# A change to a kernel

A Trainium2 kernel in raw Bass. Each change is traced through the code before it is run; then its result is given, and at the end why.

## The inputs

From the reference program:

~~~python
D_MODEL = 1024
BATCH = 1
SEQ = 512
DEPTH = 1
MEM_LEN = 256
HEAD_DIM = 64
ATTN_WIDTH = D_MODEL // 2
N_Q_HEADS = ATTN_WIDTH // HEAD_DIM
N_KV_HEADS = N_Q_HEADS // 4
Q_PER_KV = N_Q_HEADS // N_KV_HEADS
WINDOW = 128
BLOCK = 128
CONV_CH = D_MODEL // 4
CONV_WIDTH = 31
MEM_WIDTH = D_MODEL // 4
N_MEM_HEADS = MEM_WIDTH // HEAD_DIM
MIX_WIDTH = ATTN_WIDTH + CONV_CH + MEM_WIDTH
ROPE_THETA = 500000.0
ROPE_DIM = HEAD_DIM // 4
D_FF = 256 * math.ceil(8 * D_MODEL / 3 / 256)
EPS = 1e-6
Q_COLS = N_Q_HEADS * HEAD_DIM
KV_COLS = N_KV_HEADS * HEAD_DIM
GLU_COLS = 2 * CONV_CH
MQ_COLS = N_MEM_HEADS * HEAD_DIM
IN_COLS = Q_COLS + 2 * KV_COLS + GLU_COLS + MQ_COLS
SPLITS = [Q_COLS, Q_COLS + KV_COLS, Q_COLS + 2 * KV_COLS, Q_COLS + 2 * KV_COLS + GLU_COLS]
DEPTH_2 = 2
N_MIXERS = 2
N_HEADS = 16
N_KV_HEADS_2 = 4
GROUP = N_HEADS // N_KV_HEADS_2
IDX_HEADS = 8
IDX_DIM = 64
TOPK_MAX = 256
Q_BLOCK = 128
ROPE_THETA_2 = 10000.0
CONV_WIDTH_2 = 3
NORM_EPS = 1e-6
def setup_inputs(seed=0):
    out = dict(first_inputs(seed))
    for name, value in second_inputs(seed + 1).items():
        if name != "x":
            out[name + "_2"] = value
    return out
def setup_inputs(seed=0):
    import zlib
    import numpy as np
    out = dict(_drawn_inputs(seed))
    spreads = {}
    factors = {'g_q': 7.972,
     'g_k': 7.877,
     'sinks': 64.0,
     'b_dw': 3.859,
     'g_conv_ln': 2.918,
     'b_conv_ln': 8.0,
     'g_mem': 8.0,
     'g_mq': 8.0,
     'g_mk': 8.0,
     'norm1_g_2': 4.602,
     'norm2_g_2': 7.299,
     'attn_q_norm_g_2': 8.0,
     'attn_k_norm_g_2': 8.0,
     'idx_k_ln_g_2': 8.0,
     'idx_k_ln_b_2': 8.0}
    for name, (base, spread) in spreads.items():
        noise = np.random.default_rng([zlib.crc32(name.encode()), seed]).standard_normal(out[name].shape)
        drawn = base * np.exp(spread * noise) if base else spread * noise
        out[name] = __import__('jax').numpy.asarray(drawn.astype(out[name].dtype))
    for name, factor in factors.items():
        out[name] = (out[name] * factor).astype(out[name].dtype)
    return out
~~~

## The kernel

This version passes the check below. Parts that the changes do not touch are left out, as marked.

~~~python
from contextlib import ExitStack
import math
import numpy as np
import concourse.bass as bass
from concourse import mybir
ALU = mybir.AluOpType
ACT = mybir.ActivationFunctionType
F32 = mybir.dt.float32
F32R = mybir.dt.float32r
BF16 = mybir.dt.bfloat16
I32 = mybir.dt.int32
AX_X = mybir.AxisListType.X
P = 128
T = 512
# ... lines 15 to 19 left out
TT = T // P
MT = M // P
HD = 64
# ... lines 23 to 31 left out
ADA_PER_FFN = 8
# ... lines 33 to 60 left out
class Marks:
    def __init__(self, sem, keys):
        self.sem, self.keys, self.given = sem, list(keys), 0
        self.value = {k: n + 1 for n, k in enumerate(self.keys)}
        assert len(self.value) == len(self.keys)
    def at(self, key):
        assert self.keys[self.given] == key, (key, self.keys[self.given])
        self.given += 1
        return self.sem
def build(nc, A, out):
    ctx = ExitStack()
    with ctx:
        def sem(name):
            return ctx.enter_context(nc.semaphore(name))
# ... lines 75 to 86 left out
        ps = ctx.enter_context(nc.psum_tensor("ps", [P, 8 * T], F32))
# ... lines 88 to 115 left out
        ones = keep("ones", P)
# ... lines 117 to 121 left out
        tiny = keep("tiny", 2)
# ... lines 123 to 129 left out
        qstd = keep("qstd", 8 * 8)
# ... lines 131 to 137 left out
        def bank(n):
            return ps[:, n * T:(n + 1) * T]
# ... lines 140 to 151 left out
        TILES_A = ["g0", "a0", "kA", "g1", "a1", "vA", "qA0", "qA1", "qA2", "qA3", "mq0", "mq1",
                   "mk0", "mk1", "mv0", "mv1"]
        TILES_B = ["ki", "wi", "qi0", "qi1", "qi2", "qi3", "vB0", "vB1", "kB0", "kB1"] + [f"qB{t}" for t in range(8)]
        first_job, at = {}, 0
        for stage, count in (("ffn0", UP_JOBS + DOWN_JOBS), ("mixA", len(TILES_A)), ("outA", KC),
                             ("ffn1", UP_JOBS + DOWN_JOBS), ("mixB", len(TILES_B)), ("outB", KC),
                             ("ffn2", UP_JOBS + DOWN_JOBS), ("mixC", 3 * KC), ("outC", KC),
                             ("ffn3", UP_JOBS + DOWN_JOBS)):
# ... lines 160 to 234 left out
        HEADS = [t for t in TILES_A + TILES_B if has_norm(t) or has_rope(t)]
        NORMS = [t for t in HEADS if has_norm(t) and not is_query(t)]
        SQUARES = [t for t in HEADS if has_norm(t)]
# ... lines 238 to 247 left out
        RINGED = [t for t in HEADS if has_rope(t) and t[0] == "q"]
        h_sq = Marks(sem("h_sq"), SQUARES)
        sq_read = Marks(sem("sq_read"), SQUARES)
# ... lines 251 to 253 left out
        h_rstd = Marks(sem("h_rstd"), NORMS)
# ... lines 255 to 260 left out
        def ring_of(t):
            mine = [u for u in RINGED if (u in TILES_A) == (t in TILES_A)]
            return mine, mine.index(t)
        def before_in_ring(t):
            mine, n = ring_of(t)
# ... lines 266 to 281 left out
        def norm_columns(t, which):
            n = [u for u in NORMS if (u in TILES_A) == (t in TILES_A)].index(t)
            hr, count = (hrA if t in TILES_A else hrB), (2 * MT if t[:2] == "mk" else 2 * TT)
            return hr[:, which * 64 + n * 8:which * 64 + n * 8 + count]
        evac = Marks(sem("evac"), [t for t in TILES_A + TILES_B if is_token_major(t) or t == "ki" or t[0] == "g"])
        TURNED = [t for t in TILES_A + TILES_B if is_token_major(t)]
        v_turned = Marks(sem("v_turned"), TURNED)
        v_done = Marks(sem("v_done"), TURNED)
        def tile_bank(t):
            if t in TILES_B:
                return bank(TILES_B.index(t) % 4)
            m = TILES_A.index(t)
            return bank({0: 0, 1: 1, 2: 3, 3: 5}.get(m, (m + 1) % 2))
        def turn_bank(t):
            return bank(6) if t in TILES_A else tile_bank(t)
# ... lines 297 to 303 left out
        QUERIES = [t for t in TILES_A if is_query(t)], [t for t in TILES_B if is_query(t)]
# ... lines 305 to 311 left out
        def group_of(pair):
            return GROUPS[PAIRS.index(pair) // 2]
        def first_pair(group):
            return PAIRS[2 * GROUPS.index(group)]
# ... lines 316 to 322 left out
        def scores_of(pair, n):
            s = 2 * (PAIRS.index(pair) % 2)
            return ps[:, s * T:(s + 2) * T].rearrange("p (h k) -> p h k", h=2)[:, :, 0:n]
        def small2(what, pair):
            at = 4 * what + 2 * (PAIRS.index(pair) % 2)
            return small[:, at:at + 2]
        def small4(what, group):
            at = 16 + 16 * what + 4 * (GROUPS.index(group) % 4)
# ... lines 331 to 347 left out
        def low_by_pool(group):
            return group[0] == "b" and first_pair(group)[2] < TT - 1
        def kept_turned(group):
            at = (GROUPS.index(group) % 2) * T
# ... lines 352 to 357 left out
        IDX = [(b, h) for b in range(1, TT) for h in range(8)]
        i_score = Marks(sem("i_score"), IDX)
        i_relu = Marks(sem("i_relu"), IDX)
        i_sum = Marks(sem("i_sum"), IDX)
        TOPS = []
        for b in range(1, TT):
# ... lines 364 to 373 stand in the diff
            at = 4 * (m - 6) + 2 * part - 2
            return IDX[max(at, 0):at + 2] if 0 <= at < len(IDX) else []
        def index_step(m):
            return index_slot(m, 0) + index_slot(m, 1)
# ... lines 378 to 380 left out
        d_misc = Marks(sem("d_misc"),
                       ["g0_scaled", "a0_scaled", "onesA", "ident16A", "mask16A", "mem_rstd"] +
                       [("mem", k) for k in range(KC)] +
                       ["qinvA", "qscA", "qnsA", "ctr0", "ctr1", "conv_sqs", "conv_rstd", "conv_n0", "conv_n1", "geff0", "geff1", "shift3", "ki_scaled", "wi_scaled", "onesB", "ident16B", "mask16B", "ki_ctr", "ki_g",
                        "qinvB", "qscB", "qnsB", "shift4", "geff2", "geff3", "shift5", "c_scaled", "z_scaled", "shift6"])
        a_misc = Marks(sem("a_misc"),
                       ["sink8", ("tabA", "sin"), ("tabA", "abs"), ("tabA", "cos"), "mem_std", "mem_hi", "stdA",
                        "conv_sq0", "conv_sq1", "conv_std", "conv_y0", "conv_y1",
                        ("tabB", "sin"), ("tabB", "abs"), ("tabB", "cos"), "stdB"])
        shift_acc = Marks(sem("shift_acc"), [(n, q, k) for n in SHIFTED for q in range(2) for k in range(KC)])
# ... lines 391 to 396 stand in the diff
        def turned_and_kept(pair, pT, width):
            n, at = keys_of(pair), 2 * (PAIRS.index(pair) % 2) * width
            if pair[0] == "dsa":
                return (pT[:, at:at + 2 * width].rearrange("p (h k) -> p h k", h=2)[:, :, 0:n],
# ... lines 401 to 403 left out
        def after(eng, marks, key):
            eng.wait_ge(marks.sem, marks.value[key])
# ... lines 406 to 410 left out
        def _(sp):
# ... lines 412 to 415 left out
            def tile_of(w, n):
                return A[w][bass.ds(n, 1), :, :].rearrange("a p n -> (a p) n")
            def up_tile(n, i, s):
                load(first_job[f"ffn{n}"] + s, i, 4, tile_of(f"{('gate', 'up')[s % 2]}{n}", i * 2 + s // 2))
            def ffn(n):
# ... lines 421 to 427 left out
                with sp.Fori(0, KC) as j:
                    for s in range(4):
                        load(J + UP_JOBS + s, j, 4,
                             A[f"down{n}"][bass.ds(j, 1), :, DOWN_CUTS[s] * P:DOWN_CUTS[s + 1] * P]
                             .rearrange("a p n -> (a p) n"))
            def project(stage, count):
                J = first_job[stage]
                with sp.Fori(0, count // 4) as i:
                    for s in range(4):
                        load(J + s, i, 4, tile_of(WEIGHTS[stage], i * 4 + s))
            sp.dma_start(cols[:, :], A["cols"]).then_inc(consts_in, 16)
            for k in range(KC):
                if k < 2:
                    up_tile(0, 0, k)
                sp.dma_start(chunk(x, k), A["x"][k]).then_inc(x_in[k], 16)
# ... lines 443 to 445 left out
            sp.dma_start(identity[:, :], A["mats"][:, 0:P]).then_inc(identity_in, 16)
            def swap_halves(t):
                if t in TILES_A:
                    sp.wait_ge(swaps_cleared, 1)
                if t in RINGED:
# ... lines 451 to 453 left out
                    if t == "qB7":
                        after(sp, i_sum, IDX[-1])
# ... lines 456 to 459 left out
                half = 8 if t in TILES_A else HD // 2
                for head in range(0, P, HD):
                    for to, of in ((head, head + half), (head + half, head)):
                        sp.dma_start(turned(t)[to:to + half, :], straight(t)[of:of + half, :]).then_inc(rot_sem(t)[0], 16)
            def mixer(tiles, mix, last, weights):
                J = first_job[mix]
                for j in range(len(tiles) + KC):
                    if j < len(tiles):
# ... lines 468 to 470 left out
                        load(J + j, 0, 4, A[weights][j, :, 0:width])
                    else:
                        load(J + j, 0, 4, A[WEIGHTS[last]][j - len(tiles)])
                    due = [t for t in tiles if has_rope(t) and j == tiles.index(t) + {"q": 7, "k": 10 if t == "ki" else 9}[t[0]]]
# ... lines 475 to 489 left out
        def _(pool):
# ... lines 491 to 504 left out
            def ada_steps(n):
                first, last = n * ADA_PER_FFN, (n + 1) * ADA_PER_FFN - 1
# ... lines 507 to 522 left out
            def tables(which, positions, freq, turn):
# ... lines 524 to 526 left out
                pool.dma_start(tab_one.bitcast(I32), A[positions]).then_inc(pos_in, 16)
# ... lines 528 to 553 left out
            pool.dma_start(memx[:, :], A["mem"]).then_inc(stage_in, 16)
            pool.dma_start(matsA[:, :], A["mats"]).then_inc(stage_in, 16)
# ... lines 556 to 559 left out
            for j in range(LEAD, len(TILES_A) + KC):
                split(first_job["mixA"] + j)
                if j == 5:
                    pool.wait_ge(stage_in, 32)
                    pool.tensor_tensor(qA[:, :], memx[:, :], memx[:, :], ALU.mult).then_inc(g_misc.at("mem_sq"), 1)
# ... lines 565 to 573 left out
            def turned_lows():
                for group in GROUPS:
                    if low_by_pool(group):
# ... lines 577 to 579 left out
                        kept = kept_turned(group).rearrange("p (k t) -> p k t", k=2)
                        pool.tensor_tensor(to, kept, f32(high), ALU.subtract).then_inc(g_low.at(group), 1)
# ... lines 582 to 587 left out
            pool.dma_start(matsB[:, :], A["mats"]).then_inc(stage_in, 16)
# ... lines 589 to 603 left out
        def _(pe):
# ... lines 605 to 635 left out
            def first_two(js, n, pairs=1):
                hi, lo = raw_halves(n)
                if n in SHIFTED:
# ... lines 639 to 643 left out
                    mm.then_inc(p_misc.at(f"shift{n}"), 1)
                for pair in range(pairs):
                    last = pair == pairs - 1
# ... lines 647 to 712 left out
            def out_chunk(stage, k, hi, lo, ready, first=False, last=False):
# ... lines 714 to 717 left out
                for s in range(2):
                    mm = product(None, bank(s), [(weights(J + s, k), (hi[k], lo[k]))], first, last)
                    if last:
# ... lines 721 to 728 left out
            def freed(tiles, m):
                if m < 4:
                    return
                t = tiles[m - 4] if tiles is TILES_B else tiles[{4: 1, 5: 0}.get(m, m - 2)]
                if is_token_major(t):
                    after(pe, v_done if tiles is TILES_B else evac, t)
                elif t == "ki" or t[0] == "g":
                    after(pe, evac, t)
                elif t[0] == "a":
                    after(pe, glu_done, t)
                elif is_query(t) or t[:2] == "qi":
# ... lines 740 to 765 left out
            def turn_tile(tiles, m):
                t = tiles[m]
                after(pe, evac, t)
                if tiles is TILES_A and t != "vA":
                    after(pe, v_done, "vA" if t == "mv0" else "mv0")
                source = features_of(t)
                rows, blocks = (8 if t == "wi" else P), (MT if t[:2] == "mv" else TT)
                for q in range(blocks):
                    mm = pe.transpose(turn_bank(t)[:, q * rows:(q + 1) * rows], source[:, q * P:(q + 1) * P],
                                      identity[0:rows, 0:rows])
                mm.then_inc(v_turned.at(t), 1)
            def head_sum(t, mats):
# ... lines 778 to 788 stand in the diff
                        mm = pe.matmul(bank(4 if t[1] == "B" else 7)[:, at:at + 2],
                                       hs[:, (n % 2) * T + b * P:(n % 2) * T + (b + 1) * P], mats[:, P:2 * P:HD],
                                       start=True, stop=True)
                    mm.then_inc(sq_read.at(t), 1)
                    return
                if h_std.value[t] > 1:
                    after(pe, h_std, h_std.keys[h_std.value[t] - 2])
                at = 64 + 8 * (h_std.value[t] - 1)
                for b in range(MT if t[:2] == "mk" else TT):
                    mm = pe.matmul(bank(4)[:, at + 2 * b:at + 2 * b + 2],
                                   hs[:, (n % 2) * T + b * P:(n % 2) * T + (b + 1) * P], mats[:, P:2 * P:HD],
                                   start=True, stop=True)
                mm.then_inc(sq_read.at(t), 1)
            def head_spread(t):
                after(pe, h_rstd, t)
                if t == "kA":
                    after(pe, evac, "g1")
                if t == "mk0":
                    after(pe, d_misc, ("mem", KC - 1))
                elif h_normed.value[t] > 1:
                    after(pe, h_normed, h_normed.keys[h_normed.value[t] - 2])
                rstd = norm_columns(t, 1)
                for b in range(MT if t[:2] == "mk" else TT):
                    for half in range(2):
                        mm = pe.matmul(bank(5)[half * HD:(half + 1) * HD, b * P:(b + 1) * P],
                                       rstd[:, 2 * b + half:2 * b + half + 1].to_broadcast([P, HD]), identity[:, :],
                                       start=True, stop=True)
                mm.then_inc(h_spread.at(t), 1)
            def attention(pairs, score, turn, values, sums, std, beside_exp):
                for u in range(len(pairs) + 5):
                    if u == 2:
                        after(pe, a_misc, std)
# ... lines 821 to 831 left out
            def pair_score(pair, q_of, k_of, ident, mask):
                X, n = PAIRS.index(pair), keys_of(pair)
# ... lines 834 to 836 left out
                for half in range(2):
                    rows = slice(half * HD, (half + 1) * HD)
# ... lines 839 to 849 left out
            def pair_turn(pair, p, width, mats):
                X, n = PAIRS.index(pair), keys_of(pair)
                if X >= 1:
                    kept_before(PAIRS[X - 1])
                for half, to in enumerate(turned_places(pair)):
                    after(pe, u_exp, pair + (half,))
                    at = (2 * (X % 2) + half) * width
                    for c in range(n // P):
                        mm = pe.transpose(to[:, c * P:(c + 1) * P], p[:, at + c * P:at + (c + 1) * P], mats[:, 0:P])
# ... lines 859 to 861 left out
            def pair_values(pair, pT, width, values_of):
                X, n = PAIRS.index(pair), keys_of(pair)
                group = group_of(pair)
                G = GROUPS.index(group)
# ... lines 866 to 877 left out
            def group_turn(group):
                G = GROUPS.index(group)
                osb, mats = (osbA, matsA) if group[0] == "a" else (osbB, matsB)
# ... lines 881 to 883 left out
                elif G >= 1:
                    after(pe, g_lo, GROUPS[G - 1])
                for c in range(2):
                    at = (2 * (G % 2) + c) * P
                    mm = pe.transpose(bank(7)[:, c * P:(c + 1) * P], osb[:, at:at + P], mats[:, 0:P])
# ... lines 889 to 895 left out
            def betweenA(m, part):
                if part == 0 and m >= 2 and TILES_A[m - 2] in h_normed.value:
                    head_spread(TILES_A[m - 2])
                if part == 0 and is_token_major(TILES_A[m - 1]):
                    turn_tile(TILES_A, m - 1)
                if part == 0 and has_norm(TILES_A[m - 1]):
                    head_sum(TILES_A[m - 1], matsA)
                if part == 0 and m == 6:
                    after(pe, g_misc, "mem_sum")
                    for q in range(MT):
                        mm = pe.matmul(bank(7)[:, 64 + q:65 + q], qA[:, q * P:(q + 1) * P], ones[:, 0:1],
                                       start=True, stop=True)
                    mm.then_inc(p_misc.at("mem_total"), 1)
                if part == 1 and m == 7:
# ... lines 910 to 914 left out
                    mm.then_inc(p_misc.at("mem_spread"), 1)
            for m in range(2, len(TILES_A)):
                tile_job(TILES_A, "mixA", m, 1, betweenA)
            betweenA(len(TILES_A), 0)
            def sumsA(u):
                if u == LATE_TAPS + 2:
                    after(pe, d_conv, (CONV_A - 1, 1))
# ... lines 922 to 934 stand in the diff
                    for b in range(TT):
                        mm = pe.matmul(bank(5)[:, b * P:(b + 1) * P],
                                       hrA[:, 64 + 32 + b:64 + 32 + b + 1].to_broadcast([P, P]), identity[:, :],
                                       start=True, stop=True)
                    mm.then_inc(p_misc.at("conv_spread"), 1)
                    for k in range(1, 4):
                        out_chunk("outA", k, oA_hi, oA_lo, ("a", 2 * k + 1))
            def scoreA(pair):
                kind, j, b = pair
                if PAIRS_A.index(pair) == 1:
                    after(pe, d_conv, (LEAVES_BANK[1], 1))
                if b == 0 and kind == "win":
                    after(pe, h_roped, f"qA{j}")
# ... lines 948 to 951 left out
                if kind == "win":
                    n, lo = (P, 0) if b == 0 else (2 * P, (b - 1) * P)
                    pair_score(pair, lambda rows: qA[rows, j * T + b * P:j * T + (b + 1) * P],
# ... lines 955 to 971 left out
            out_chunk("outA", 5, oA_hi, oA_lo, "c1", last=True)
# ... lines 973 to 976 left out
            def index_pair(pair):
                I = IDX.index(pair[0])
# ... lines 979 to 982 left out
                after_nth(pe, i_relu, I - 1)
                for half, (b, h) in enumerate(pair):
                    n = (b + 1) * P
                    rows = slice(half * HD, (half + 1) * HD)
                    pe.matmul(bank(6 + half)[:, 0:n], qi[rows, (h // 2) * T + b * P:(h // 2) * T + (b + 1) * P],
                              ki[rows, 0:n], start=True, stop=True).then_inc(i_score.at((b, h)), 1)
            def betweenB(m, part):
                if part == 0 and m == 5:
                    head_spread("ki")
                if part == 0 and TILES_B[m - 2] in h_normed.value and m > 4:
                    head_spread(TILES_B[m - 2])
                if part == 0 and m == 3:
                    after(pe, evac, "ki")
                    pe.matmul(bank(6), matsB[:, P:2 * P], kraw[:, :], start=True, stop=True)\
                        .then_inc(p_misc.at("ki_total"), 1)
# ... lines 998 to 1051 left out
        def _(act):
# ... lines 1053 to 1068 left out
            def norm(n, shift):
# ... lines 1070 to 1081 left out
                for k in range(KC):
# ... lines 1083 to 1087 left out
                    act.activation(chunk(h_hi, k), chunk(tmp, k % (2 if n == 0 else 3)), ACT.Identity, bias=shift[:, k:k + 1])\
# ... lines 1089 to 1092 left out
            def tables(which, sign):
                after(act, g_misc, (which, "clamp"))
                act.activation(tab_sin, tab_one, ACT.Sin, scale=sign).then_inc(a_misc.at((which, "sin")), 1)
                act.activation(tab_two, tab_one, ACT.Abs).then_inc(a_misc.at((which, "abs")), 1)
                after(act, a_misc, (which, "abs"))
                act.activation(tab_cos, tab_two, ACT.Sin, bias=tiny[:, 1:2], scale=-1.0)\
                    .then_inc(a_misc.at((which, "cos")), 1)
            def ffn(n, shift, next_gain=None):
                norm(2 * n, shift)
                J = first_job[f"ffn{n}"]
                def up(i, first=False):
                    for s in range(4):
# ... lines 1105 to 1107 left out
                        elif not (first and s == 0):
# ... lines 1109 to 1113 left out
                        elif first and s % 2 == 0 and u < RAW_PAIRS.get(2 * n, 0):
# ... lines 1115 to 1117 left out
                            else:
                                act.activation(chunk(tmp, u), chunk(tmp, u), ACT.Silu, bias=shift_out(2 * n, 0))\
                                    .then_inc(silu_done, 1)
                        elif s % 2 == 0:
# ... lines 1122 to 1128 left out
                def down(i, last):
                    for s in range(8):
                        if not (last and s >= 8 - LEAD):
# ... lines 1132 to 1155 left out
                        raw_high(i * 4 + s, next_gain, r)
            def exp_table():
                act.activation(token_std[:, 0:1], flat[:, 0:1], ACT.Exp)
            def head_square(t, hs, src=None):
# ... lines 1160 to 1167 stand in the diff
                act.activation(dest, tile_bank(t), ACT.Copy, scale=gain).then_inc(h_scaled.at(t), 1)
            def head_gain(t, gain, dest):
                if t == "kB0":
                    after(act, v_turned, "vB1")
                W = M if t[:2] == "mk" else T
                act.activation(dest, tile_bank(t)[:, 0:W], ACT.Copy, scale=gain).then_inc(h_gained.at(t), 1)
            def keep_tile(t, m, dest, scale=1.0):
                after(act, v_turned, t)
                of = turn_bank(t)[:, 0:{"mv": M, "wi": TT * 8}.get(t[:2], T)]
                if t != "wi":
                    of = of.rearrange("p (h d) -> p h d", d=HD)
                act.activation(dest, of, ACT.Copy, scale=scale).then_inc(v_done.at(t), 1)
# ... lines 1180 to 1187 stand in the diff
                std = norm_columns(t, 0)
                at = 64 + 8 * (h_std.value[t] - 1)
                act.activation(std, bank(4)[:, at:at + std.shape[-1]], ACT.Sqrt, bias=tiny[:, 0:1], scale=1.0 / HD)\
                    .then_inc(h_std.at(t), 1)
            def exp_pair(pair, p, width, qsc):
                X, n = PAIRS.index(pair), keys_of(pair)
# ... lines 1194 to 1196 left out
                for half in range(2):
                    at = (2 * (X % 2) + half) * width
                    act.activation(p[:, at:at + n], scores_of(pair, n)[:, half, :], ACT.Exp,
                                   bias=small2(1, pair)[:, half:half + 1], scale=qsc[:, q + half:q + half + 1])\
                        .then_inc(u_exp.at(pair + (half,)), 1)
            def keep_turned(pair, pT, width):
                X, n = PAIRS.index(pair), keys_of(pair)
# ... lines 1204 to 1206 left out
            def sink_exp(group):
                after(act, s_shift, PAIRS[2 * GROUPS.index(group) + 1])
                act.activation(small4(0, group), small4(0, group), ACT.Exp).then_inc(s_exp.at(group), 1)
            def group_high(group):
# ... lines 1211 to 1213 left out
                if low_by_pool(group):
                    if group == ("b", 0):
                        after(act, h_roped, "qB7")
                    before = [g for g in GROUPS[:GROUPS.index(group)] if low_by_pool(g)]
# ... lines 1218 to 1233 left out
            act.activation(sink8[:, :], col("sinks", 0, 8), ACT.Copy).then_inc(a_misc.at("sink8"), 1)
# ... lines 1235 to 1251 left out
            head_square("kA", hsA)
            after(act, d_misc, "g0_scaled")
            act.activation(sig[:, :], sig[:, :], ACT.Sigmoid).then_inc(evac.at("g0"), 1)
            for m in range(2, len(TILES_A) + 1):
                t = TILES_A[m - 1]
                act.wait_ge(job_done, J + m + RING)
                if has_norm(t) and t != "kA":
                    head_square(t, hsA)
                if is_query(t):
                    head_scale(t, col("g_q" if t[0] == "q" else "g_mq"), straight(t) if t[0] == "q" else chunk(mq, int(t[2])))
                elif t == "kA":
                    head_gain(t, col("g_k"), straight(t))
                elif t[:2] == "mk":
                    head_gain(t, col("g_mk"), chunk(mk, int(t[2]), M))
                elif t in ("vA", "mv0", "mv1"):
# ... lines 1267 to 1270 left out
                    act.activation(features_of(t), tile_bank(t)[:, 0:T if t == "vA" else M], ACT.Copy)\
                        .then_inc(evac.at(t), 1)
                elif t == "g1":
                    after(act, glu_done, "a0")
# ... lines 1275 to 1280 stand in the diff
                    keep_tile(t, m - 1, values_place(vA, 0, 2 * TT))
                if t[:2] == "mv":
                    keep_tile(t, m - 1, values_place(mv, int(t[2]) * 2 * MT, 2 * MT))
                if m == 6:
                    after(act, p_misc, "mem_total")
                    act.activation(hrA[:, 40:40 + MT], bank(7)[:, 64:64 + MT], ACT.Sqrt, bias=tiny[:, 0:1], scale=1.0 / D)\
                        .then_inc(a_misc.at("mem_std"), 1)
                if m == 9:
                    after(act, d_misc, ("mem", KC - 1))
                    act.activation(mh_hi[:, :], memx[:, :], ACT.Copy).then_inc(a_misc.at("mem_hi"), 1)
                if m == 13:
                    query_std("A", 8 * len(QUERIES[0]))
            def conv_part(u):
                if u in (LATE_TAPS + 5, LATE_TAPS + 6):
                    for c in [u - LATE_TAPS - 5]:
                        after(act, d_misc, f"ctr{c}")
                        act.activation(chunk(hsA, c), chunk(conv, c), ACT.Square).then_inc(a_misc.at(f"conv_sq{c}"), 1)
                if u == 25:
                    after(act, p_misc, "conv_var")
                    act.activation(hrA[:, 32:32 + TT], bank(5)[:, 0:TT], ACT.Sqrt, bias=tiny[:, 0:1], scale=1.0 / (2 * P))\
                        .then_inc(a_misc.at("conv_std"), 1)
                if u == 26:
                    for c in range(2):
                        after(act, d_misc, f"conv_n{c}")
                        act.activation(chunk(conv, c), chunk(conv, c), ACT.Silu, bias=col("cln_b", c))\
                            .then_inc(a_misc.at(f"conv_y{c}"), 1)
                if u == 27:
                    for c in range(2):
                        after(act, a_misc, f"conv_y{c}")
# ... lines 1310 to 1318 left out
            act.activation(kraw[:, :], kraw[:, :], ACT.Identity, bias=shift_out(3, 0)).then_inc(evac.at("ki"), 1)
            lead(J + 1)
            for m in range(2, len(TILES_B) + 1):
                t = TILES_B[m - 1]
                act.wait_ge(job_done, J + m + RING)
                if has_norm(t):
                    head_square(t, hsB)
                if t[:2] in ("qB", "qi"):
                    head_scale(t, col("g_q2") if t[:2] == "qB" else 1.0, straight(t))
                elif t[:2] == "kB":
                    head_gain(t, col("g_k2"), straight(t))
                elif t == "wi":
                    after(act, d_misc, "wi_scaled")
                    act.activation(features_of(t), features_of(t), ACT.Identity, bias=shift_out(3, 1)[0:8, :])\
                        .then_inc(evac.at(t), 1)
                else:
# ... lines 1335 to 1340 stand in the diff
                if m == 3:
                    keep_tile("wi", 1, wi[:, :], WI_SCALE)
                if t[:2] == "vB":
                    keep_tile(t, m - 1, values_place(vB, int(t[2]) * 2 * TT, 2 * TT))
                if m == 4:
                    head_std("ki")
                if t in h_std.value:
                    head_std(t)
                for b, h in index_step(m):
                    n = (b + 1) * P
                    I = IDX.index((b, h))
                    after(act, i_score, (b, h))
                    after_nth(act, i_sum, I - 2)
                    act.activation(relu[:, (I % 2) * T:(I % 2) * T + n], bank(6 + I % 2)[:, 0:n], ACT.Relu)\
                        .then_inc(i_relu.at((b, h)), 1)
            query_std("B", 8 * len(QUERIES[1]))
# ... lines 1357 to 1362 left out
            for i in range(2):
                for q in range(12):
# ... lines 1365 to 1367 left out
                    if (i, q) == (0, 0):
                        after(act, d_misc, "c_scaled")
                        act.activation(chunk(c_sb, 0), chunk(c_sb, 0), ACT.Identity, bias=shift_out(5, 0)).then_inc(c_done, 1)
                    elif role == 0:
# ... lines 1372 to 1380 left out
        def _(dve):
# ... lines 1382 to 1597 left out
            def narrow(which, mats, ident, mask):
                at = MATS["mask"][0]
                dve.tensor_copy(ident[:, :], mats[:, 0:P]).then_inc(d_misc.at("ident16" + which), 1)
                dve.tensor_copy(mask[:, :], mats[:, at:at + 2 * P]).then_inc(d_misc.at("mask16" + which), 1)
            def head_rstd(t):
                after(dve, h_std, t)
                dve.reciprocal(norm_columns(t, 1), norm_columns(t, 0)).then_inc(h_rstd.at(t), 1)
# ... lines 1605 to 1624 left out
            def query_inverse(which, count, qsc, qns):
                after(dve, a_misc, "std" + which)
                dve.reciprocal(qinv[:, 0:count], qstd[:, 0:count]).then_inc(d_misc.at("qinv" + which), 1)
                after(dve, d_misc, "qinv" + which)
                dve.tensor_scalar(qsc[:, 0:count], qinv[:, 0:count], SCALE, None, ALU.mult)\
                    .then_inc(d_misc.at("qsc" + which), 1)
                dve.tensor_scalar(qns[:, 0:count], qinv[:, 0:count], -SCALE, None, ALU.mult)\
                    .then_inc(d_misc.at("qns" + which), 1)
# ... lines 1633 to 1664 left out
            def group_norm(group, osb):
# ... lines 1666 to 1675 left out
                else:
                    dve.reciprocal(inverse, out_[:, :, HD:HV].rearrange("p u d -> p (u d)")).then_inc(o_inv.at(group), 1)
                after(dve, o_inv, group)
                after_nth(dve, o_turned, G - 2)
                dve.tensor_tensor(osb[:, (G % 2) * 2 * P:(G % 2 + 1) * 2 * P].rearrange("p (u d) -> p u d", d=HD),
                                  out_[:, :, 0:HD], inverse.unsqueeze(2).to_broadcast([P, 4, HD]), ALU.mult)\
# ... lines 1682 to 1696 left out
            dve.memset(ones[:, :], 1.0).then_inc(job_done, RING)
            dve.memset(tiny[:, 0:1], EPS).then_inc(w_lo_done, RING)
            dve.memset(tiny[:, 1:2], math.pi / 2).then_inc(hid_done, 2)
# ... lines 1700 to 1741 left out
            for m in range(2, len(TILES_A) + 1):
                t = TILES_A[m - 1]
                if t == "a0":
# ... lines 1745 to 1750 left out
                    ones_beside(vA, 2 * TT)
                    ones_beside(mv, 4 * MT).then_inc(d_misc.at("onesA"), 1)
                if t == "a1":
                    after(dve, evac, "g1")
# ... lines 1755 to 1762 stand in the diff
                    after(dve, a_misc, "mem_std")
                    dve.reciprocal(hrA[:, 64 + 40:64 + 40 + MT], hrA[:, 40:40 + MT]).then_inc(d_misc.at("mem_rstd"), 1)
                for step, c in taps[done:done + TAPS_AT.get(m, 0)]:
                    conv_tap(step, c)
                done += TAPS_AT.get(m, 0)
                if ropes_at(TILES_A, m) == ["kA"]:
                    after(dve, a_misc, ("tabA", "cos"))
                for r in ropes_at(TILES_A, m):
                    head_rope(r, ropA, kA[:, :] if r == "kA" else chunk(qA, int(r[2])))
                if m == 8:
                    after(dve, p_misc, "mem_spread")
# ... lines 1774 to 1776 left out
                n = TILES_A[m - 2]
                if n in h_normed.value:
                    head_norm(n, straight(n) if n == "kA" else chunk(mk, int(n[2]), M))
                if m == 14:
                    query_inverse("A", 8 * len(QUERIES[0]), qscA, qnsA)
            def conv_part(u):
                if 1 <= u <= LATE_TAPS:
                    conv_tap(CONV_A - LATE_TAPS - 1 + u, 1)
                if u in (LATE_TAPS + 4, LATE_TAPS + 5):
                    after(dve, p_misc, "conv_total")
                    for c in [u - LATE_TAPS - 4]:
                        dve.scalar_tensor_tensor(chunk(conv, c), bank(5), -1.0 / (2 * P), chunk(conv, c), ALU.mult,
                                                 ALU.add).then_inc(d_misc.at(f"ctr{c}"), 1)
                if u == LATE_TAPS + 7:
                    after(dve, a_misc, "conv_sq1")
                    dve.tensor_tensor(chunk(hsA, 0), chunk(hsA, 0), chunk(hsA, 1), ALU.add).then_inc(d_misc.at("conv_sqs"), 1)
                if u == 26:
                    after(dve, a_misc, "conv_std")
                    dve.reciprocal(hrA[:, 64 + 32:64 + 32 + TT], hrA[:, 32:32 + TT]).then_inc(d_misc.at("conv_rstd"), 1)
                    after(dve, p_misc, "conv_spread")
# ... lines 1797 to 1804 left out
            after(dve, a_misc, "sink8")
# ... lines 1806 to 1814 left out
            def index_sum(b, h):
                n = (b + 1) * P
                I = IDX.index((b, h))
# ... lines 1818 to 1820 left out
                after(dve, i_relu, (b, h))
# ... lines 1822 to 1842 left out
            ones_beside(vB, 4 * TT).then_inc(d_misc.at("onesB"), 1)
            narrow("B", matsB, ident16B, mask16B)
            done = 0
            for m in range(2, len(TILES_B) + 1):
                if m == 2:
                    after(dve, p_misc, "ki_total")
                    dve.scalar_tensor_tensor(kraw[:, :], bank(6), -1.0 / HD, kraw[:, :], ALU.mult, ALU.add)\
                        .then_inc(d_misc.at("ki_ctr"), 1)
                n = "ki" if m == 4 else TILES_B[m - 2]
                if n in h_rstd.value and m > 4:
                    head_rstd(n)
                if m == 4:
                    after(dve, a_misc, ("tabB", "cos"))
# ... lines 1856 to 1858 left out
                if m == 4:
                    head_rstd("ki")
                for part in range(2):
                    rounds = TOPS_AT.get(m, (0, 0))[part]
                    for b, r in ROUND_LIST[done:done + rounds]:
                        take_top(b, r)
                    done += rounds
                    for b, h in index_slot(m, part):
                        index_sum(b, h)
                if n in h_normed.value and m > 3:
                    head_norm(n, straight(n))
# ... lines 1870 to 1876 stand in the diff
            project("outB", 4, modc[:, 2 * KC:3 * KC], geff[:, KC:2 * KC])
            ffn(2, geff[:, KC:2 * KC], modc[:, 3 * KC:4 * KC], modc[:, 5 * KC:6 * KC], geff[:, 2 * KC:3 * KC])
            norm(5, geff[:, 2 * KC:3 * KC], modc[:, 6 * KC:7 * KC])
            for l in range(2):
                dve.memset(zc[:, l * (PAD_B + T):l * (PAD_B + T) + PAD_B], 0.0)
# ... lines 1882 to 1923 left out
def matrices():
# ... lines 1925 to 1927 left out
    for p in range(P):
        head, d = p // HD, p % HD
        m[p, P + head * HD:P + (head + 1) * HD] = 1.0
        for width, theta, n in ((16, 500000.0, 0), (HD, 10000.0, 1)):
# ... lines 1932 to 1946 left out
def heads_apart(w, axis, order):
    w = np.moveaxis(np.asarray(w), axis, 0)
    w = w.reshape((-1, HD) + w.shape[1:])[order]
    return np.moveaxis(w.reshape((-1,) + w.shape[2:]), 0, axis)
def layout(v):
    a = {}
    mats, freq = matrices()
    a["mats"] = mats
# ... lines 1955 to 2016 left out
~~~

## The check

Each version is built for the chip and then run in the instruction-level simulator with its race detector on. The run must end, and the outputs must be finite and agree with the reference within bounds. A version can fail by a data race, a semaphore race, a deadlock, NaN or inf, wrong values, a read of memory that it has not written, or a refusal by the build. The simulator fills memory that was never written with NaN and refuses most reads of bytes that still belong to an earlier tile.

## Change 1, to the kernel above

~~~diff
--- before.py
+++ after.py
@@ -364,10 +364,10 @@
             TOPS += [(b, "tri")] + [(b, r, s) for r in range(ROUNDS) for s in ("max", "take")] + [(b, "mask")]
         top = Marks(sem("top"), TOPS)
         ROUND_LIST = [(b, r) for b in range(1, TT) for r in range(ROUNDS)]
-        TOPS_AT = {8: (0, 1), 9: (4, 1), 10: (5, 2), 11: (4, 1), 12: (0, 2), 13: (3, 0), 14: (3, 0), 15: (3, 0), 16: (3, 0),
-                   17: (1, 0)}
+        TOPS_AT = {8: (0, 1), 9: (4, 1), 10: (5, 2), 11: (4, 1), 12: (0, 2), 13: (3, 0), 14: (3, 0), 15: (2, 0), 16: (2, 0)}
+        TOPS_IN_PAIRS = {5: 1, 6: 1, **{u: 1 for u in range(7, 21)}, 21: 1, 22: 1}
         TOP_EARLY = sum(before + between for before, between in TOPS_AT.values())
-        TAPS_AT = {2: 3, 3: 3, 4: 6, 5: 6, 6: 5, 7: 6, 8: 3, 9: 5, 10: 5, 11: 5, 12: 4}
+        TAPS_AT = {2: 3, 3: 3, 4: 6, 5: 6, 6: 5, 7: 6, 8: 3, 9: 5, 10: 5, 11: 4, 12: 3}
         LATE_TAPS = 2 * CONV_A - sum(TAPS_AT.values())
         LEAVES_BANK = [CONV_A - 1, CONV_A - LATE_TAPS - 1]
         def index_slot(m, part):
@@ -391,6 +391,11 @@
         g_misc = Marks(sem("g_misc"), [("tabA", s) for s in ["pos"] + TAB] + ["mem_sq", "mem_sum4", "mem_sum2", "mem_sum"] +
                        [("tabB", s) for s in ["pos"] + TAB])
         p_misc = Marks(sem("p_misc"), ["mem_total", "mem_spread", "conv_total", "conv_var", "conv_spread", "shift3", "ki_total", "shift4", "shift5", "shift6"])
+        TURNED_SQUARES = [t for t in SQUARES if t[:2] == "qA" or t in ("qB2", "qB3", "qB4", "qB5")]
+        sq_kept = Marks(sem("sq_kept"), TURNED_SQUARES)
+        def squares_of(t):
+            at = (h_sq.value[t] - 1) % 2 * T
+            return (hsA if t in TILES_A else hsB)[:, at:at + T]
         def query_column(pair):
             kind, j, b = pair
             return (j + 4 if kind == "mem" else j) * 2 * TT + b * 2
@@ -778,11 +783,23 @@
                 after(pe, h_sq, t)
                 n = h_sq.value[t] - 1
                 hs = hsA if mats is matsA else hsB
+                if t in TURNED_SQUARES:
+                    if t == "qA0":
+                        after(pe, a_misc, "mem_std")
+                    elif t == "qB2":
+                        after(pe, i_relu, IDX[-1])
+                    else:
+                        after(pe, sq_kept, TURNED_SQUARES[TURNED_SQUARES.index(t) - 1])
+                    for b in range(TT):
+                        mm = pe.transpose(bank(6 if t[1] == "B" else 7)[:, b * P:(b + 1) * P],
+                                          squares_of(t)[:, b * P:(b + 1) * P], mats[:, 0:P])
+                    mm.then_inc(sq_read.at(t), 1)
+                    return
                 if is_query(t):
                     if t == "qB0":
                         after(pe, h_std, "kB1")
-                    if t == "qA0":
-                        after(pe, a_misc, "mem_std")
+                    if t in ("mq0", "qB6"):
+                        after(pe, sq_kept, {"mq0": "qA3", "qB6": "qB5"}[t])
                     q = QUERIES[t[1] == "B"].index(t)
                     for b in range(TT):
                         at = q * 2 * TT + b * 2
@@ -922,13 +939,11 @@
                     for c in range(2):
                         mm = pe.matmul(bank(5), ones[:, :], chunk(conv, c), start=c == 0, stop=c == 1)
                     mm.then_inc(p_misc.at("conv_total"), 1)
-                if LATE_TAPS + 9 <= u < LATE_TAPS + 9 + TT:
-                    b = u - LATE_TAPS - 9
-                    if b == 0:
-                        after(pe, d_misc, "conv_sqs")
-                    mm = pe.matmul(bank(5)[:, b:b + 1], hsA[:, b * P:(b + 1) * P], ones[:, 0:1], start=True, stop=True)
-                    if b == TT - 1:
-                        mm.then_inc(p_misc.at("conv_var"), 1)
+                if u == LATE_TAPS + 9:
+                    after(pe, d_misc, "conv_sqs")
+                    for b in range(TT):
+                        mm = pe.matmul(bank(5)[:, b:b + 1], hsA[:, b * P:(b + 1) * P], ones[:, 0:1], start=True, stop=True)
+                    mm.then_inc(p_misc.at("conv_var"), 1)
                 if u == len(PAIRS_A) + 2:
                     out_chunk("outA", 0, oA_hi, oA_lo, ("a", 1), True)
                     after(pe, d_misc, "conv_rstd")
@@ -1160,8 +1175,17 @@
                 n = h_sq.value[t] - 1
                 W = M if t[:2] == "mk" else T
                 after_nth(act, sq_read, n - 2)
+                if n >= 2 and SQUARES[n - 2] in TURNED_SQUARES:
+                    after(act, sq_kept, SQUARES[n - 2])
                 act.activation(hs[:, (n % 2) * T:(n % 2) * T + W], tile_bank(t)[:, 0:W] if src is None else src,
                                ACT.Square).then_inc(h_sq.at(t), 1)
+            def keep_squares(t):
+                after(act, sq_read, t)
+                turned_, first = bank(6 if t[1] == "B" else 7), QUERIES[t[1] == "B"].index(t) * 2 * TT
+                for n in range(2 * TT):
+                    kept = act.activation(squares_of(t)[:, n * HD:(n + 1) * HD], turned_[:, n * HD:(n + 1) * HD], ACT.Identity,
+                                          accum_out=qstd[:, first + n:first + n + 1])
+                kept.then_inc(sq_kept.at(t), 1)
             def head_scale(t, gain, dest):
                 if t in RINGED and before_in_ring(t):
                     after(act, h_sin, before_in_ring(t))
@@ -1180,8 +1204,14 @@
             def values_place(v, first, count):
                 return v[:, first * HV:(first + count) * HV].rearrange("p (h d) -> p h d", d=HV)[:, :, 0:HD]
             def query_std(which, count):
+                mine = [QUERIES[which == "B"].index(t) for t in TURNED_SQUARES if t[1] == which]
+                first, last = 2 * TT * mine[0], 2 * TT * (mine[-1] + 1)
+                after(act, sq_kept, {"A": "qA3", "B": "qB5"}[which])
+                act.activation(qstd[:, first:last], qstd[:, first:last], ACT.Sqrt, bias=tiny[:, 0:1], scale=1.0 / HD)
+                if first:
+                    act.activation(qstd[:, 0:first], bank(4)[:, 0:first], ACT.Sqrt, bias=tiny[:, 0:1], scale=1.0 / HD)
                 after(act, sq_read, QUERIES[which == "B"][-1])
-                act.activation(qstd[:, 0:count], bank(4 if which == "B" else 7)[:, 0:count], ACT.Sqrt, bias=tiny[:, 0:1],
+                act.activation(qstd[:, last:count], bank(4 if which == "B" else 7)[:, last:count], ACT.Sqrt, bias=tiny[:, 0:1],
                                scale=1.0 / HD).then_inc(a_misc.at("std" + which), 1)
             def head_std(t):
                 after(act, sq_read, t)
@@ -1275,6 +1305,8 @@
                     act.activation(sig[:, :], tile_bank(t), ACT.Sigmoid).then_inc(evac.at(t), 1)
                 if m < len(TILES_A):
                     lead(J + m)
+                if t in TURNED_SQUARES:
+                    keep_squares(t)
                 if t in h_std.value:
                     head_std(t)
                 if t == "vA":
@@ -1335,6 +1367,8 @@
                     act.activation(features_of(t), tile_bank(t), ACT.Copy).then_inc(evac.at(t), 1)
                 if m < len(TILES_B):
                     lead(J + m)
+                if t in TURNED_SQUARES:
+                    keep_squares(t)
                 if m == 3:
                     after(act, d_misc, "ki_ctr")
                     head_square("ki", hsB, src=kraw[:, :])
@@ -1755,8 +1789,10 @@
                     dve.wait_ge(job_done, J + m + RING)
                     dve.tensor_tensor(glu[:, PAD_A + T + PAD_A:2 * (PAD_A + T)], sig[:, :], tile_bank(t),
                                       ALU.mult).then_inc(glu_done.at(t), 1)
-                if TILES_A[m - 2] in h_rstd.value:
+                if TILES_A[m - 2] in h_rstd.value and TILES_A[m - 2] != "mk0":
                     head_rstd(TILES_A[m - 2])
+                if m == 12:
+                    head_rstd("mk0")
                 if m == 6:
                     narrow("A", matsA, ident16A, mask16A)
                 if m == 7:
@@ -1870,7 +1906,8 @@
             def topB(u):
                 if u == 1:
                     head_rope("qB7", ropB, chunk(qB, 7))
-                for b, r in ROUND_LIST[TOP_EARLY + u - 7:TOP_EARLY + u - 6] if u >= 7 else []:
+                at = TOP_EARLY + sum(n for v, n in TOPS_IN_PAIRS.items() if v < u)
+                for b, r in ROUND_LIST[at:at + TOPS_IN_PAIRS.get(u, 0)]:
                     take_top(b, r)
             query_inverse("B", 8 * len(QUERIES[1]), qscB, qnsB)
             attention(PAIRS_B, qnsB, pTB, T, osbB, topB)
~~~

### Trace

1. Hunks in order.
 - TOPS_AT / TOPS_IN_PAIRS / TAPS_AT: DVE schedule of top rounds and conv taps; LATE_TAPS grows by 2.
 - New semaphore `sq_kept`, list TURNED_SQUARES (qA0–3, qB2–5), and `squares_of`.
 - `head_sum`: those tiles are transposed into bank 7 (A) or 6 (B); new waits for mq0 and qB6.
 - `sumsA`: the four conv_var matmuls now share one u.
 - `head_square`: extra wait. `keep_squares`: eight ACT sums into `qstd`.
 - `query_std`: split into up to three Sqrts.
 - ACT loops A and B: `keep_squares` calls.
 - DVE: `head_rstd("mk0")` moves from m=14 to m=12.
 - `topB`: reads TOPS_IN_PAIRS.

2. Top rounds. The new TOPS_AT sums to 1+5+7+5+2+3+3+2+2 = 30 (old 33). TOPS_IN_PAIRS has u=5..22, 18 entries, so 48 in all. The old code took 33 plus one per u from 7. ROUNDS is left out; 16 rounds for each of three blocks gives 48, and old rounds then ended at u=21. Does b=2 finish too late? Its rounds are indices 16–31, so the last two fall at u=5 and 6; b=3 runs u=7..22. With pairs ordered by block, b=2 scores start near u=16 and b=3 near u=24. No cycle is visible.

3. Taps. TAPS_AT falls from 51 to 49. With 31 taps per channel, LATE_TAPS goes from 11 to 13 and LEAVES_BANK[1] to 17. First late trip: u=1, `conv_tap(31-13-1+1, 1)` = step 18. Last: u=13, step 30. conv_total is at PE u=15, ctr at DVE u=17 and 18, squares at ACT u=18 and 19, conv_sqs at u=20, conv_var at PE u=22, conv_std at ACT u=25. The merged block keeps `after(pe, d_misc, "conv_sqs")` ahead of all four matmuls and one increment after the last. The construction of `taps` is left out. The printed order holds.

4. Turned squares, A. qA0 is SQUARES index 1, so slot 1; `squares_of` uses `(value-1) % 2`, the same slot as `head_square`. Transposes go to bank 7, columns b*128. Is mem_total still being read there? `after(pe, a_misc, "mem_std")` closes it. qA1 waits for sq_kept of qA0, and mq0 for qA3, so bank 7 is never written while ACT reads it. ACT gives sq_kept(qA0) in iteration m=7, after sq_read given by PE at m=7 part 0; PE needs it at m=8. No cycle.

5. `keep_squares`. n = 2b+half sums 64 features of token block b into column 8q+n, which is the old column `q*2*TT + b*2 + half`. ACT may read PSUM and write SBUF, and the accumulator output sums along the free dim (the Trainium skill's ScalarE activation-table page). The scratch output overwrites squares PE has already read, because `after(act, sq_read, t)` precedes it. `head_square` of n waits for sq_kept of n-2. `qstd` in B is rewritten only after ACT waited for d_misc "ki_ctr", a later value than "qinvA". This closes.

6. Turned squares, B. Bank 6 last held index scores; `after(pe, i_relu, IDX[-1])` guards qB2. IDX[22:24] falls at m=12 part 0, while head_sum(qB2) belongs to TILES_B index 12, near m=13, and ACT's relu is in iteration 12. No deadlock there. A later attention write into bank 6 that needs `u_exp` comes after `keep_squares` on ACT.

7. `head_rstd("mk0")` at DVE m=12 waits for h_std from ACT iteration 13. Can ACT 13 need anything DVE does after that point? It needs PE's head_sum(mk0) in betweenA(13,0). Tiles 12 and 13 free tiles mq0 and mq1, which are queries. The ropes' slots in `ropes_at` are left out; only a rope of an earlier qA tile placed at m=12 or later could close a cycle. NORMS order kA, mk0, mk1 is kept. Nothing printed closes one.

8. `query_std("A")`: mine = 0..3, first=0, last=32, count=48. The part that reads bank 7 comes after `after(act, sq_read, "mq1")`. Safe.

9. `query_std("B")`: mine = 2..5, first=16, last=48, count=64. ACT waits for sq_kept(qB5), takes the root of qstd[16:48], and then issues `act.activation(qstd[:, 0:first], bank(4)[:, 0:first], ...)`. The wait `after(act, sq_read, QUERIES[which == "B"][-1])` comes only after that. Are columns 0–15 ready? Yes: sq_read(qB5) was waited on and follows qB0 and qB1.

10. Who else touches bank 4 then? qB6 and qB7 are not turned; `head_sum` writes `bank(4 if t[1] == "B" else 7)[:, at:at + 2]` at columns 48–63. Their waits are h_sq and, for qB6, sq_kept(qB5). qB7's h_sq is given by ACT in iteration m=18, the last, just before `query_std`. Between that increment and the bank 4 read ACT performs head_scale(qB7), whose ring wait concerns an earlier tile, and the first Sqrt. Neither waits for sq_read of qB6 or qB7; head_square(qB7) waits only for sq_read(qB5). PE's wait for h_sq(qB7) makes its write follow the square, not the later Sqrt read. So four pairs of PE columns and an ACT read share bank 4 with no order either way.

11. Do disjoint columns save it? The Trainium skill's PSUM page says no two engines may access one bank and quadrant at once, disjoint columns included, and asks for guarding by bank. Both accesses span all 128 partitions. The kernel itself guards such columns: a norm tile waits for the previous tile's h_std before writing other bank 4 columns, and qB0 waits for h_std(kB1). Before the change, every bank 4 read in `query_std` came after the last sq_read.

12. Weighing. Steps 2–8 show no certain fault; the left-out rope slots are the only open cycle. Step 10 is a missing order in printed lines, present on every schedule as an unordered pair, though the small matmuls may often finish before ACT gets there. The forecast is a race report on PSUM bank 4: PE's qB7 sums against ACT's early read of columns 0–15.

Verdict before the run: it fails with a data race (chance of passing: 32 in 100).

### Result

The version failed with a data race.

~~~text
PsumBankConflict: PSUM bank conflict (core 0): PE WRITE(ps) and the earlier Activation READ(ps) both use PSUM bank 4, partitions 0-31, and nothing orders them: the earlier instruction is Activation instruction #654 and engine PE is only synchronized with Activation instructions through #651.
Prior Instruction I-8139 : ACT Activation out=[dt.float32@qstd_set:[[64, 128], [1, 16]]] in=[dt.float32@ps_set+2048:[[4096, 128], [1, 16]], dt.float32@tiny_set:[[2, 128], [1, 1]], 0.015625, 0] func=ActivationFunctionType.Sqrt 
Current Instruction I-4281 :  PE Matmult wait:S[h_sq]>=20 out=[dt.float32@ps_set+2104:[[4096, 128], [1, 2]]] in=[dt.float32@matsB_set+128:[[512, 128], [64, 2]], dt.float32@hsB_set+512:[[1024, 128], [1, 128]]] start_tensor_calc=True stop_tensor_calc=True tile_size=(128, 128) tile_position=(0, 0) 
~~~

## Trying a fix

Step 10 found it. Activation #654 is the Sqrt of columns 0–15, and PE's offset 2104 is bank 4 column 56, hence qB7. Placing the `sq_read` wait before `if first:` orders the writes of qB6 and qB7 ahead of both bank 4 reads.

~~~diff
--- before.py
+++ after.py
@@ -1209,7 +1209,7 @@
                 after(act, sq_kept, {"A": "qA3", "B": "qB5"}[which])
                 act.activation(qstd[:, first:last], qstd[:, first:last], ACT.Sqrt, bias=tiny[:, 0:1], scale=1.0 / HD)
+                after(act, sq_read, QUERIES[which == "B"][-1])
                 if first:
                     act.activation(qstd[:, 0:first], bank(4)[:, 0:first], ACT.Sqrt, bias=tiny[:, 0:1], scale=1.0 / HD)
-                after(act, sq_read, QUERIES[which == "B"][-1])
                 act.activation(qstd[:, last:count], bank(4 if which == "B" else 7)[:, last:count], ACT.Sqrt, bias=tiny[:, 0:1],
                                scale=1.0 / HD).then_inc(a_misc.at("std" + which), 1)
~~~

ACT reads bank 4 only after sq_read(qB7), which follows every query sum on PE. No deadlock is added: PE needs sq_kept(qB5) and h_sq(qB7), both given earlier on ACT. The Sqrt of the kept columns stays early, and no count changes. The remaining risk is a fault that the stop hid in the second attention, such as the moved top rounds; the printed order there looks sound, so a pass is likely. Chance of passing: 84 in 100.

The patched version passed the check.

The run confirms that moving the `sq_read` wait removes the conflict and that nothing it hid fails in the simulator; the patched version was not run on a chip. It is a cure: the last query sums now precede both bank 4 reads. The change's other hunks passed together, so none is proven alone.

## Why change 1 failed

By the Trainium skill's PSUM page two engines' accesses to one bank and quadrant must be ordered, disjoint columns included. Before the change the single bank 4 read in `query_std` stood after the wait on the last `sq_read`, so it came after the sums of qB6 and qB7 too. The change put the read of columns 0 to 15 ahead of that wait. An overlap on a chip raises PSUM_COLLISION and mostly spoils the read; the run does not show whether the two would overlap in time there.

The trace in hindsight. Steps 9 to 11 decided it, and the forecast named the right fault.

One statement in step 10 is false. "head_square(qB7) waits only for sq_read(qB5)": the change also adds a wait for `sq_kept` of qB5, its `SQUARES[n - 2]`; neither wait covers qB6 or qB7. The message names only a write of qB7; whether qB6's sums were unordered too rests on left-out lines.

The doubt in step 7 rested on the left-out rope slots. The patched version keeps that move of `head_rstd("mk0")`, so in the simulator it closes no cycle. Step 2 rested on the left-out ROUNDS, and its "near u=16" and "near u=24" on left-out pair lists.

To carry over. When one PSUM read is split and part of it is moved ahead of a semaphore wait, check which accesses by another engine to the same bank and quadrant that wait had ordered before the read, even in columns the moved part does not read.
